# A change to a kernel

A Trainium2 kernel in Tile. Each change is traced through the code before it is run; then its result is given, and at the end why.

## The inputs

From the reference program:

~~~python
D_MODEL = 1024
BATCH = 1
SEQ = 256
DEPTH = 2
N_MIXERS = 2
A_CONFIGS = ((128, 1), (512, 4), (2048, 16))
A_GROUPS = len(A_CONFIGS)
A_HEADS = 16
A_HEAD_DIM = D_MODEL // A_HEADS
A_WIDTH = A_HEADS * A_HEAD_DIM
N_BUCKETS = 32
MAX_DISTANCE = 2048
B_HEADS = 4
B_DK = D_MODEL // 2 // B_HEADS
B_DV = D_MODEL // B_HEADS
B_QK = B_HEADS * B_DK
B_V = B_HEADS * B_DV
B_GATE_RANK = 16
B_TAU = 16.0
B_CHUNK = 64
B_IN = 2 * B_QK + B_V + B_GATE_RANK + B_V
D_FF = 2816
CONV_W = 3
EPS = 1e-6
NEG_INF = -1e30
N_A = (DEPTH + 1) // 2
N_B = DEPTH // 2
kernel_name = "hybrid_dilated_gla_convffn"
_drawn_inputs = setup_inputs
def setup_inputs(seed: int = 0) -> dict:
    key = jax.random.key(seed)
    ks = jax.random.split(key, 24)
    f32 = jnp.float32
    nrm = lambda k, shape, s: jax.random.normal(k, shape, f32) * s
    D = D_MODEL
    return {
        "x": nrm(ks[0], (BATCH, SEQ, D), 1.0),
        "c": nrm(ks[1], (BATCH, D), 1.0),
        "w_in_a": nrm(ks[2], (N_A, D, A_GROUPS * 3 * A_WIDTH), D ** -0.5),
        "w_out_a": nrm(ks[3], (N_A, A_WIDTH, D), A_WIDTH ** -0.5),
        "rel_bias": nrm(ks[4], (N_BUCKETS, A_GROUPS * A_HEADS), 0.5),
        "w_in_b": nrm(ks[5], (N_B, D, B_IN), D ** -0.5),
        "w_gate_b": nrm(ks[6], (N_B, B_GATE_RANK, B_QK), B_GATE_RANK ** -0.5),
        "b_gate_b": nrm(ks[7], (N_B, B_QK), 0.1),
        "gnorm_b": 1.0 + nrm(ks[8], (N_B, B_DV), 0.02),
        "w_out_b": nrm(ks[9], (N_B, B_V, D), B_V ** -0.5),
        "norm_mix": 1.0 + nrm(ks[10], (DEPTH, D), 0.02),
        "norm_ffn": 1.0 + nrm(ks[11], (DEPTH, D), 0.02),
        "w_ada": nrm(ks[12], (DEPTH, D, 6 * D), 0.5 * D ** -0.5),
        "b_ada": nrm(ks[13], (DEPTH, 6 * D), 0.02),
        "w_up": nrm(ks[14], (DEPTH, D, 2 * D_FF), D ** -0.5),
        "conv_w": nrm(ks[15], (DEPTH, CONV_W, 2 * D_FF), CONV_W ** -0.5),
        "conv_b": nrm(ks[16], (DEPTH, 2 * D_FF), 0.02),
        "w_down": nrm(ks[17], (DEPTH, D_FF, D), D_FF ** -0.5),
        "norm_final": 1.0 + nrm(ks[18], (D,), 0.02),
    }
def setup_inputs(seed=0):
    import zlib
    import numpy as np
    out = dict(_drawn_inputs(seed))
    spreads = {}
    factors = {'b_gate_b': 6.001,
     'gnorm_b': 8.0,
     'norm_mix': 6.756,
     'norm_ffn': 6.659,
     'conv_b': 6.834,
     'norm_final': 2.894}
    for name, (base, spread) in spreads.items():
        noise = np.random.default_rng([zlib.crc32(name.encode()), seed]).standard_normal(out[name].shape)
        drawn = base * np.exp(spread * noise) if base else spread * noise
        out[name] = __import__('jax').numpy.asarray(drawn.astype(out[name].dtype))
    for name, factor in factors.items():
        out[name] = (out[name] * factor).astype(out[name].dtype)
    return out
~~~

## The kernel

This version passes the check below.

~~~python
import math
from contextlib import ExitStack
import numpy as np
import concourse.bass as bass
import concourse.tile as tile
from concourse import mybir
from concourse.masks import make_identity
from concourse._compat import with_exitstack
F32 = mybir.dt.float32
F32R = mybir.dt.float32r
U32 = mybir.dt.uint32
AF = mybir.ActivationFunctionType
ALU = mybir.AluOpType
P = 128
D = 1024
T = 256
KT = D // P
E = 64
NPAIR = 8
NG = 3
FF = 2816
NFF = FF // P
NH_B = 4
CH = 64
EPS = 1e-6
NEG = -1e30
CONFIGS = ((128, 1), (512, 4), (2048, 16))
N_BUCKETS = 32
MAX_DISTANCE = 2048
BROW = 384
C_BADA = 0
C_NMIX = C_BADA + 96
C_NFFN = C_NMIX + 16
C_NFIN = C_NFFN + 16
C_CW = C_NFIN + 8
C_CB = C_CW + 2 * 3 * 44
C_BG = C_CB + 2 * 44
C_GN = C_BG + 4
C_END = C_GN + 2
ADA_ORDER = [x for kt in range(KT) for x in ((0, kt), (1, kt))]
ADA_ORDER += [(2, kt) for kt in range(KT)]
ADA_ORDER += [x for kt in range(KT) for x in ((3, kt), (4, kt))]
ADA_ORDER += [(5, kt) for kt in range(KT)]
@with_exitstack
def trunk(ctx: ExitStack, tc: tile.TileContext, I, out):
    nc = tc.nc
    PSUM = bass.MemoryType.PSUM
    const = ctx.enter_context(tc.tile_pool(name="const", bufs=1))
    state = ctx.enter_context(tc.tile_pool(name="state", bufs=1))
    wraw = ctx.enter_context(tc.tile_pool(name="wraw", bufs=4))
    wspl = ctx.enter_context(tc.tile_pool(name="wspl", bufs=3))
    tmp = ctx.enter_context(tc.tile_pool(name="tmp", bufs=3))
    psum = ctx.enter_context(tc.tile_pool(name="psum", bufs=8, space=PSUM))
    dram = ctx.enter_context(tc.tile_pool(name="dram", bufs=1, space=bass.MemoryType.DRAM))
    def bank(name="ps"):
        return psum.tile([P, 512], F32, tag="ps", name=name)
    mm = nc.tensor.matmul
    tb_pool = tc.tile_pool(name="tab", bufs=1)
    tb = tb_pool.__enter__()
    c_row = tb.tile([1, D], F32, name="c_row")
    nc.sync.dma_start(c_row, I["c"])
    small = const.tile([P, C_END], F32, name="small")
    nc.sync.dma_start(small, I["small"])
    def col(at):
        return small[:, at : at + 1]
    ones_row = const.tile([1, P], F32, name="ones_row")
    nc.vector.memset(ones_row, 1.0)
    ones_d = const.tile([P, P], F32, name="ones_d")
    nc.vector.memset(ones_d, 1.0 / D)
    ones_v = const.tile([P, P], F32, name="ones_v")
    nc.vector.memset(ones_v, 1.0 / 256)
    eps = const.tile([P, 1], F32, name="eps")
    nc.vector.memset(eps, EPS)
    ident = const.tile([P, P], F32, name="ident")
    make_identity(nc, ident)
    c_bc = const.tile([P, D], F32, name="c_bc")
    for n in range(2):
        ps = bank()
        mm(ps, ones_row, c_row[:, 512 * n : 512 * n + 512], start=True, stop=True)
        nc.scalar.activation(c_bc[:, 512 * n : 512 * n + 512], ps, AF.Silu)
    mod = {}
    def ada_chunk(l, n):
        raw = wraw.tile([P, 2048], F32, tag="raw", name="ada_raw")
        nc.sync.dma_start(raw, I["w_ada"][l, n])
        for s in range(2):
            piece, kt = ADA_ORDER[2 * n + s]
            dot = tmp.tile([P, 1], F32, tag="dot", name="dot", bufs=4)
            junk = tmp.tile([P, D], F32, tag="junk", name="junk", bufs=1)
            nc.vector.tensor_tensor_reduce(
                junk, raw[:, D * s : D * s + D], c_bc,
                op0=ALU.mult, op1=ALU.add, scale=1.0, scalar=0.0, accum_out=dot,
            )
            m = state.tile([P, 1], F32, tag=f"mod{l}{piece}{kt}", name="mod")
            b = col(C_BADA + 48 * l + 8 * piece + kt)
            if piece in (1, 4):
                g = col((C_NMIX if piece == 1 else C_NFFN) + 8 * l + kt)
                sc = tmp.tile([P, 1], F32, tag="sc", name="sc", bufs=4)
                nc.vector.tensor_scalar(sc, dot, b, 1.0, op0=ALU.add, op1=ALU.add)
                nc.vector.tensor_tensor(m, sc, g, op=ALU.mult)
            else:
                nc.vector.tensor_tensor(m, dot, b, op=ALU.add)
            mod[l, piece, kt] = m
    def split(src, n):
        raw = wraw.tile([P, 2048], F32, tag="raw", name="raw")
        nc.sync.dma_start(raw[:, :n], src)
        hi = wspl.tile([P, 2048], F32R, tag="whi", name="whi")
        lo = wspl.tile([P, 2048], F32R, tag="wlo", name="wlo")
        nc.scalar.copy(hi[:, :n], raw[:, :n])
        nc.vector.tensor_tensor(lo[:, :n], raw[:, :n], hi[:, :n].bitcast(F32), op=ALU.subtract)
        return hi, lo
    def mm3(ps, a, b, start, stop):
        mm(ps, a[0], b[0], start=start, stop=False)
        mm(ps, a[0], b[1], start=False, stop=False)
        mm(ps, a[1], b[0], start=False, stop=stop)
    x = []
    for kt in range(KT):
        x.append(state.tile([P, T], F32, tag=f"x{kt}", name="x"))
    def hpart(name, dt, n=KT):
        return [state.tile([P, T], dt, tag=f"{name}{k}", name=name) for k in range(n)]
    def rstd_of(acc, ones):
        ps = bank("ms")
        mm(ps[:, :T], ones, acc, start=True, stop=True)
        ln = tmp.tile([P, T], F32, tag="ln", name="ln", bufs=2)
        nc.scalar.activation(ln, ps[:, :T], AF.Ln, bias=eps[:, 0:1])
        r = tmp.tile([P, T], F32, tag="rstd", name="rstd", bufs=2)
        nc.scalar.activation(r, ln, AF.Exp, scale=-0.5)
        return r
    sumsq = [None]
    def add_square(kt):
        sq = tmp.tile([P, T], F32, tag="sq", name="sq")
        nc.scalar.activation(sq, x[kt], AF.Square)
        if kt == 0:
            sumsq[0] = sq
        else:
            acc = tmp.tile([P, T], F32, tag="sqacc", name="sqacc")
            nc.vector.tensor_tensor(acc, sumsq[0], sq, op=ALU.add)
            sumsq[0] = acc
    h_hi, h_lo = hpart("hhi", F32R), hpart("hlo", F32R)
    def normed(l, sub, h_32=None):
        r = rstd_of(sumsq[0], ones_d)
        for kt in range(KT):
            xr = tmp.tile([P, T], F32, tag="xr", name="xr")
            a, sh = mod[l, 3 * sub + 1, kt], mod[l, 3 * sub, kt]
            nc.vector.scalar_tensor_tensor(xr, x[kt], a[:, 0:1], r, op0=ALU.mult, op1=ALU.mult)
            nc.scalar.activation(h_hi[kt], xr, AF.Identity, bias=sh[:, 0:1])
            nc.vector.scalar_tensor_tensor(
                h_lo[kt], xr, sh[:, 0:1], h_hi[kt].bitcast(F32), op0=ALU.add, op1=ALU.subtract
            )
            if h_32 is not None:
                nc.scalar.activation(h_32[kt], xr, AF.Identity, bias=sh[:, 0:1])
        return [(h_hi[kt], h_lo[kt]) for kt in range(KT)]
    def residual(l, sub, kt, ps):
        g = mod[l, 3 * sub + 2, kt]
        nc.vector.scalar_tensor_tensor(x[kt], ps, g[:, 0:1], x[kt], op0=ALU.mult, op1=ALU.add)
    def parts(w, at, n=P):
        return w[0][:, at : at + n], w[1][:, at : at + n]
    tab = tb.tile([33, 48], F32, name="tab")
    nc.sync.dma_start(tab[:32, :], I["rel_bias"])
    nc.vector.memset(tab[32:33, :], 1.0)
    oh = tb.tile([33, NG * BROW], F32, name="oh")
    nc.sync.dma_start(oh, I["onehot"])
    rows = tb.tile([16, NG, BROW], F32, name="rows")
    for g in range(NG):
        ps = bank()
        mm(ps[:16, :BROW], tab[:, 16 * g : 16 * g + 16], oh[:, BROW * g : BROW * g + BROW],
           start=True, stop=True)
        nc.vector.tensor_copy(rows[:, g], ps[:16, :BROW])
    rows_d = dram.tile([16, NG, BROW], F32, name="rows_d")
    nc.sync.dma_start(rows_d, rows)
    tb_pool.__exit__(None, None, None)
    at_pool = tc.tile_pool(name="att", bufs=2)
    att = at_pool.__enter__()
    def load_bias(u):
        b = att.tile([P, 2, NG, T], F32, tag="bias", name="bias")
        r = rows_d[:, :, :]
        for hh in range(2):
            src = bass.AP(r.tensor, r.offset + (2 * u + hh) * NG * BROW, [[1, P], [BROW, NG], [1, T]])
            nc.sync.dma_start(b[:, hh], src)
        return b
    for kt in range(KT):
        nc.sync.dma_start(x[kt], I["xT"][kt])
    for kt in range(KT):
        add_square(kt)
    w0 = []
    for kt in range(KT):
        ada_chunk(0, kt)
        w0.append(split(I["wqkv0"][kt], 1152))
    h = normed(0, 0)
    o_hi, o_lo = [], []
    rest = [(0, n) for n in range(8, 24)] + [(1, n) for n in range(24)]
    def backwards(ap):
        *rest, (fs, fn) = ap.ap
        return bass.AP(ap.tensor, ap.offset + fs * (fn - 1), [*rest, [-fs, fn]])
    def attend(u, q, k, v, bias):
        p_t = []
        for hh in range(2):
            e = slice(E * hh, E * hh + E)
            s1, s2, s0 = bank("s1"), bank("s2"), bank("s0")
            for g in range(NG):
                d = s1[:, T * g : T * g + T] if g < 2 else s2[:, :T]
                mm(d, q[g][e, P:T], k[g][e, :], start=True, stop=True)
            for g in range(NG):
                mm(s0[:, P * g : P * g + P], q[g][e, 0:P], k[g][e, 0:P], start=True, stop=True)
            b = bias[:, hh]
            p1 = att.tile([P, NG, T], F32, tag="p1", name="p1")
            p0 = att.tile([P, NG, P], F32, tag="p0", name="p0")
            m = tmp.tile([P, 8], F32, tag="m", name="m")
            ttr = nc.vector.tensor_tensor_reduce
            ttr(p1[:, 0:2, :], s1.rearrange("p (a b) -> p a b", a=2), backwards(b[:, 0:2, :]),
                op0=ALU.add, op1=ALU.max, scale=1.0, scalar=-3e38, accum_out=m[:, 0:1])
            ttr(p1[:, 2, :], s2[:, :T], backwards(b[:, 2, :]),
                op0=ALU.add, op1=ALU.max, scale=1.0, scalar=m[:, 0:1], accum_out=m[:, 1:2])
            ttr(p0, s0[:, : NG * P].rearrange("p (a b) -> p a b", a=NG), backwards(b[:, :, 0:P]),
                op0=ALU.add, op1=ALU.max, scale=1.0, scalar=-3e38, accum_out=m[:, 2:3])
            nc.vector.tensor_scalar(m[:, 3:5], m[:, 1:3], -1.0, None, op0=ALU.mult)
            nc.scalar.activation(p1, p1, AF.Exp, bias=m[:, 3:4], accum_out=m[:, 5:6])
            nc.scalar.activation(p0, p0, AF.Exp, bias=m[:, 4:5], accum_out=m[:, 6:7])
            rd = tmp.tile([P, 2], F32, tag="rd", name="rd")
            nc.vector.reciprocal(rd, m[:, 5:7])
            nc.vector.tensor_scalar(p1, p1, rd[:, 0:1], None, op0=ALU.mult)
            nc.vector.tensor_scalar(p0, p0, rd[:, 1:2], None, op0=ALU.mult)
            pt0 = att.tile([P, NG, T], F32, tag="pt0", name="pt0")
            pt1 = att.tile([P, NG, P], F32, tag="pt1", name="pt1")
            t0, t1, t2 = bank("t0"), bank("t1"), bank("t2")
            for g in range(NG):
                d = t0[:, T * g : T * g + T] if g < 2 else t1[:, :T]
                nc.tensor.transpose(d[:, 0:P], p0[:, g, :], ident)
                nc.tensor.transpose(d[:, P:T], p1[:, g, 0:P], ident)
                nc.tensor.transpose(t2[:, P * g : P * g + P], p1[:, g, P:T], ident)
            nc.scalar.copy(pt0[:, 0:2, :].rearrange("p a b -> p (a b)"), t0)
            nc.vector.tensor_copy(pt0[:, 2, :], t1[:, :T])
            nc.vector.tensor_copy(pt1.rearrange("p a b -> p (a b)"), t2[:, : NG * P])
            p_t.append((pt0, pt1))
        po = bank("po")
        for g in range(NG):
            for hh in range(2):
                mm(po[E * hh : E * hh + E, :T], v[0][:, P * g + E * hh : P * g + E * hh + E],
                   p_t[hh][0][:, g, :], start=(g == 0), stop=False)
        for g in range(NG):
            for hh in range(2):
                mm(po[E * hh : E * hh + E, P:T], v[1][:, P * g + E * hh : P * g + E * hh + E],
                   p_t[hh][1][:, g, :], start=False, stop=(g == NG - 1))
        hi = att.tile([P, T], F32R, tag=f"ohi{u}", name="ohi", bufs=1)
        lo = att.tile([P, T], F32R, tag=f"olo{u}", name="olo", bufs=1)
        nc.scalar.copy(hi, po[:, :T])
        nc.vector.tensor_tensor(lo, po[:, :T], hi.bitcast(F32), op=ALU.subtract)
        o_hi.append(hi)
        o_lo.append(lo)
    for u in range(NPAIR):
        bias = load_bias(u)
        q = [att.tile([P, T], F32, tag=f"q{g}", name="q") for g in range(NG)]
        k = [att.tile([P, T], F32, tag=f"k{g}", name="k") for g in range(NG)]
        v = [att.tile([P, NG * P], F32, tag=f"v{t}", name="v") for t in range(2)]
        if u == 0:
            pqk = [bank("pqk") for _ in range(2 * NG)]
            pv = [bank("pv") for _ in range(2)]
            for kt in range(KT):
                s, e = kt == 0, kt == KT - 1
                for i in range(2 * NG):
                    mm3(pqk[i][:, :T], parts(w0[kt], P * i), h[kt], s, e)
                wv = parts(w0[kt], 6 * P, NG * P)
                for t in range(2):
                    ht = [y[:, P * t : P * t + P] for y in h[kt]]
                    mm3(pv[t][:, : NG * P], ht, wv, s, e)
            for g in range(NG):
                nc.scalar.mul(q[g], pqk[2 * g][:, :T], 0.125)
                nc.vector.tensor_copy(k[g], pqk[2 * g + 1][:, :T])
        else:
            for g in range(NG):
                w = split(I["wqk"][u - 1, g], 2048)
                pq, pk = bank("pq"), bank("pk")
                for kt in range(KT):
                    s, e = kt == 0, kt == KT - 1
                    mm3(pq[:, :T], parts(w, 2 * P * kt), h[kt], s, e)
                    mm3(pk[:, :T], parts(w, 2 * P * kt + P), h[kt], s, e)
                nc.scalar.mul(q[g], pq[:, :T], 0.125)
                nc.vector.tensor_copy(k[g], pk[:, :T])
            pv = [bank("pv") for _ in range(2)]
            for half in range(2):
                w = split(I["wv"][u - 1, half], 1536)
                for k4 in range(4):
                    kt = 4 * half + k4
                    wv = parts(w, 384 * k4, 384)
                    for t in range(2):
                        ht = [y[:, P * t : P * t + P] for y in h[kt]]
                        mm3(pv[t][:, :384], ht, wv, kt == 0, kt == KT - 1)
        nc.scalar.copy(v[0], pv[0][:, :384])
        nc.vector.tensor_copy(v[1], pv[1][:, :384])
        attend(u, q, k, v, bias)
        for n in range(5 * u, 5 * u + 5):
            ada_chunk(*rest[n])
    o = list(zip(o_hi, o_lo))
    def project(src, o, l, sub):
        for n in range(4):
            w = split(src[n], 2048)
            for i in range(2):
                ps = bank("py")
                for kt in range(KT):
                    mm3(ps[:, :T], parts(w, 2 * P * kt + P * i), o[kt], kt == 0, kt == KT - 1)
                residual(l, sub, 2 * n + i, ps[:, :T])
                add_square(2 * n + i)
    project(I["w_out_a"], o, 0, 0)
    at_pool.__exit__(None, None, None)
    def ffn(l):
        h = normed(l, 1)
        with tc.tile_pool(name=f"ffn{l}", bufs=2) as pool:
            g_hi = [pool.tile([P, T], F32R, tag=f"ghi{i}", name="ghi", bufs=1) for i in range(NFF)]
            g_lo = [pool.tile([P, T], F32R, tag=f"glo{i}", name="glo", bufs=1) for i in range(NFF)]
            for i in range(NFF):
                w = split(I["w_up"][l, i], 2048)
                pu = [bank("pa"), bank("pb")]
                for kt in range(KT):
                    for s in range(2):
                        mm3(pu[s][:, :T], parts(w, 2 * P * kt + P * s), h[kt], kt == 0, kt == KT - 1)
                ab = []
                for s in range(2):
                    f = i + NFF * s
                    cw = [col(C_CW + 132 * l + 44 * j + f) for j in range(3)]
                    r = pool.tile([P, T], F32, tag=f"r{s}", name="r")
                    u = pu[s]
                    nc.scalar.activation(r, u[:, :T], AF.Identity, scale=cw[2], bias=col(C_CB + 44 * l + f))
                    nc.vector.scalar_tensor_tensor(r[:, 1:T], u[:, 0 : T - 1], cw[1], r[:, 1:T],
                                                   op0=ALU.mult, op1=ALU.add)
                    nc.vector.scalar_tensor_tensor(r[:, 2:T], u[:, 0 : T - 2], cw[0], r[:, 2:T],
                                                   op0=ALU.mult, op1=ALU.add)
                    ab.append(r)
                sa = pool.tile([P, T], F32, tag="sa", name="sa")
                nc.scalar.activation(sa, ab[0], AF.Silu)
                g32 = pool.tile([P, T], F32, tag="g32", name="g32")
                nc.vector.tensor_tensor(g32, sa, ab[1], op=ALU.mult)
                nc.scalar.copy(g_hi[i], g32)
                nc.vector.tensor_tensor(g_lo[i], g32, g_hi[i].bitcast(F32), op=ALU.subtract)
            for f in range(KT):
                ps = bank("pd")
                for half in range(2):
                    w = split(I["w_down"][l, f, half], 11 * P)
                    for j in range(11):
                        i = 11 * half + j
                        mm3(ps[:, :T], parts(w, P * j), (g_hi[i], g_lo[i]), i == 0, i == NFF - 1)
                residual(l, 1, f, ps[:, :T])
                add_square(f)
    ffn(0)
    gl_pool = tc.tile_pool(name="gla", bufs=1)
    gla = gl_pool.__enter__()
    h_32 = [gla.tile([P, T], F32, tag=f"ohi{k}", name="h32", bufs=1) for k in range(KT)]
    h = normed(1, 0, h_32)
    def gt(shape, name, dt=F32, bufs=1, tag=None):
        return gla.tile(shape, dt, tag=tag or name, name=name, bufs=bufs)
    causal = gt([P, P], "causal")
    nc.sync.dma_start(causal, I["causal"])
    w_gl = gt([P, KT * 16], "w_gl")
    nc.sync.dma_start(w_gl, I["w_glr"])
    w_g = gt([16, 512], "w_g")
    nc.sync.dma_start(w_g, I["w_gate"])
    ps = bank("glr")
    for kt in range(KT):
        mm(ps[:16, :T], w_gl[:, 16 * kt : 16 * kt + 16], h_32[kt], start=kt == 0, stop=kt == KT - 1)
    glr = gt([16, T], "glr")
    nc.vector.tensor_copy(glr, ps[:16, :T])
    nbg = gt([P, NH_B], "nbg")
    nc.vector.tensor_scalar(nbg, small[:, C_BG : C_BG + 4], -1.0, None, op0=ALU.mult)
    nz = gt([P, NH_B * T], "nz", tag="A")
    for hd in range(NH_B):
        ps = bank("z")
        mm(ps[:, :T], w_g[:, P * hd : P * hd + P], glr, start=True, stop=True)
        nc.scalar.activation(nz[:, T * hd : T * hd + T], ps[:, :T], AF.Identity,
                             scale=-1.0, bias=nbg[:, hd : hd + 1])
    ea = gt([P, NH_B * T], "ea", tag="B")
    nc.scalar.activation(ea, nz, AF.Abs)
    nc.scalar.activation(ea, ea, AF.Exp, scale=-1.0)
    nc.scalar.activation(ea, ea, AF.Ln, bias=1.0)
    sp = gt([P, NH_B * T], "sp", tag="C")
    nc.vector.scalar_tensor_tensor(sp, nz, 0.0, ea, op0=ALU.max, op1=ALU.add)
    keep = gt([P, NH_B * T], "keep", tag="D")
    nc.vector.memset(keep, 1.0)
    nc.vector.memset(keep.rearrange("p (n c) -> p n c", c=CH)[:, :, 0:1], 0.0)
    cs = gt([P, NH_B * T], "cs")
    nc.vector.tensor_tensor_scan(cs, keep, sp, 0.0, op0=ALU.mult, op1=ALU.add)
    cs3 = cs.rearrange("p (n c) -> p n c", c=CH)
    last = cs3[:, :, CH - 1 : CH]
    e_q, e_k, e_d = (gt([P, NH_B * T], n, tag=t) for n, t in (("e_q", "A"), ("e_k", "B"), ("e_d", "D")))
    nc.scalar.activation(e_q, cs, AF.Exp, scale=-1.0 / 16)
    nc.scalar.activation(e_k, cs, AF.Exp, scale=1.0 / 16)
    dl = gt([P, NH_B * T], "dl", tag="C")
    nc.vector.tensor_tensor(dl.rearrange("p (n c) -> p n c", c=CH), cs3,
                            last.to_broadcast([P, NH_B * 4, CH]), op=ALU.subtract)
    nc.scalar.activation(e_d, dl, AF.Exp, scale=1.0 / 16)
    dec = gt([P, NH_B * 4], "dec")
    nc.scalar.activation(dec, last.rearrange("p n c -> p (n c)"), AF.Exp, scale=-1.0 / 16)
    q_t, k_t, k_d = [], [], []
    for hd in range(NH_B):
        w = split(I["w_qk_b"][hd], 2048)
        pq, pk = bank("pq"), bank("pk")
        for kt in range(KT):
            s, e = kt == 0, kt == KT - 1
            mm3(pq[:, :T], parts(w, 2 * P * kt), h[kt], s, e)
            mm3(pk[:, :T], parts(w, 2 * P * kt + P), h[kt], s, e)
        c = slice(T * hd, T * hd + T)
        for lst, ps, ee, scale, nm in ((q_t, pq, e_q, P ** -0.5, "qt"), (k_t, pk, e_k, None, "kt"), (k_d, pk, e_d, None, "kd")):
            t = gt([P, T], f"{nm}{hd}")
            if scale is None:
                nc.vector.tensor_tensor(t, ps[:, :T], ee[:, c], op=ALU.mult)
            else:
                nc.vector.scalar_tensor_tensor(t, ps[:, :T], scale, ee[:, c], op0=ALU.mult, op1=ALU.mult)
            lst.append(t)
    pv = [[bank("pv") for _ in range(2)] for _ in range(2)]
    for n in range(4):
        w = split(I["w_v_b"][n], 2048)
        for i in range(2):
            kt = 2 * n + i
            for t in range(2):
                ht = [y[:, P * t : P * t + P] for y in h[kt]]
                for s in range(2):
                    mm3(pv[t][s], ht, parts(w, D * i + 512 * s, 512), kt == 0, kt == KT - 1)
    v = [gt([P, D], f"v{t}") for t in range(2)]
    for t in range(2):
        nc.scalar.copy(v[t][:, 0:512], pv[t][0])
        nc.vector.tensor_copy(v[t][:, 512:D], pv[t][1])
    r_g = []
    o_ps = []
    o_n = []
    for hd in range(NH_B):
        a_t = []
        ps = bank("a")
        for t in range(2):
            c = slice(P * t, P * t + P)
            mm(ps[:, c], k_t[hd][:, c], q_t[hd][:, c], start=True, stop=True)
            a = gt([P, P], f"a{t}", bufs=2)
            nc.gpsimd.memset(a, 0.0)
            nc.vector.copy_predicated(a, causal.bitcast(U32), ps[:, c])
            a_t.append(a)
        ps = bank("kdt")
        kd = gt([P, T], "kdT", bufs=2)
        for t in range(2):
            c = slice(P * t, P * t + P)
            nc.tensor.transpose(ps[:, c], k_d[hd][:, c], ident)
        nc.vector.tensor_copy(kd, ps[:, :T])
        vh = slice(T * hd, T * hd + T)
        st = []
        for n in range(3):
            t, r = n // 2, slice(CH * (n % 2), CH * (n % 2) + CH)
            ps = bank("kv")
            mm(ps[:, :T], kd[r, P * t : P * t + P], v[t][r, vh], start=True, stop=True)
            s = gt([P, T], f"st{n}")
            if n == 0:
                nc.vector.tensor_copy(s, ps[:, :T])
            else:
                nc.vector.scalar_tensor_tensor(s, st[-1], dec[:, 4 * hd + n : 4 * hd + n + 1], ps[:, :T],
                                               op0=ALU.mult, op1=ALU.add)
            st.append(s)
        po = bank("o")
        for et in range(2):
            ev = slice(T * hd + P * et, T * hd + P * et + P)
            for t in range(2):
                d = po[:, T * et + P * t : T * et + P * t + P]
                mm(d, v[t][:, ev], a_t[t], start=True, stop=False)
                for n in range(2 * t, 2 * t + 2):
                    if n:
                        mm(po[:, T * et + CH * n : T * et + CH * n + CH],
                           st[n - 1][:, P * et : P * et + P], q_t[hd][:, CH * n : CH * n + CH],
                           start=False, stop=(n % 2 == 1))
        sq = gt([P, 2 * T], "osq")
        nc.scalar.activation(sq, po, AF.Square)
        acc = gt([P, T], "oacc")
        nc.vector.tensor_tensor(acc, sq[:, 0:T], sq[:, T : 2 * T], op=ALU.add)
        rr = rstd_of(acc, ones_v)
        if hd % 2 == 0:
            on2 = gt([P, 4, T], "on", tag="DC"[hd // 2])
        on = on2[:, 2 * (hd % 2) : 2 * (hd % 2) + 2, :]
        for et in range(2):
            nc.vector.scalar_tensor_tensor(on[:, et, :], po[:, T * et : T * et + T], col(C_GN + et), rr,
                                           op0=ALU.mult, op1=ALU.mult)
        o_n.append(on)
    for n in range(4):
        w = split(I["w_r_b"][n], 2048)
        pr = [bank("pr"), bank("pr")]
        for kt in range(KT):
            for s in range(2):
                mm3(pr[s][:, :T], parts(w, 2 * P * kt + P * s), h[kt], kt == 0, kt == KT - 1)
        if n % 2 == 0:
            r4 = gt([P, 4, T], "rg", tag="AB"[n // 2])
        for s in range(2):
            r = r4[:, 2 * (n % 2) + s, :]
            nc.scalar.copy(r, pr[s][:, :T])
            r_g.append(r)
    o = []
    for i in range(KT):
        sr = gt([P, T], "sr", bufs=2)
        nc.scalar.activation(sr, r_g[i], AF.Silu)
        og = gt([P, T], "og", bufs=2)
        nc.vector.tensor_tensor(og, o_n[i // 2][:, i % 2, :], sr, op=ALU.mult)
        hi, lo = gt([P, T], f"ohi{i}", F32R), gt([P, T], f"olo{i}", F32R)
        nc.scalar.copy(hi, og)
        nc.vector.tensor_tensor(lo, og, hi.bitcast(F32), op=ALU.subtract)
        o.append((hi, lo))
    project(I["w_out_b"], o, 1, 0)
    gl_pool.__exit__(None, None, None)
    ffn(1)
    r = rstd_of(sumsq[0], ones_d)
    for kt in range(KT):
        y = tmp.tile([P, T], F32, tag="xr", name="y")
        nc.vector.scalar_tensor_tensor(y, x[kt], col(C_NFIN + kt), r, op0=ALU.mult, op1=ALU.mult)
        nc.sync.dma_start(out[kt], y)
def _bias_onehot():
    oh = np.zeros((33, NG, BROW), np.float32)
    dist = np.arange(383) - 127
    exact = N_BUCKETS // 2
    n = np.maximum(dist, exact).astype(np.float32)
    large = exact + (
        np.log(n / np.float32(exact)) / np.float32(math.log(MAX_DISTANCE / exact)) * np.float32(N_BUCKETS - exact)
    ).astype(np.int32)
    bucket = np.where(dist < exact, dist, np.minimum(large, N_BUCKETS - 1))
    for g, (window, dilation) in enumerate(CONFIGS):
        ok = (dist >= 0) & (dist <= window) & (dist % dilation == 0)
        for j in range(383):
            oh[bucket[j] if ok[j] else 32, g, j] = 1.0 if ok[j] else NEG
    return oh.reshape(33, NG * BROW)
def _laid_out(a):
    A = {}
    def vec(v):
        return v.reshape(-1, P).T
    A["c"] = a["c"]
    A["small"] = np.concatenate(
        [vec(a[n]) for n in ("b_ada", "norm_mix", "norm_ffn", "norm_final", "conv_w", "conv_b", "b_gate_b", "gnorm_b")],
        axis=1,
    )
    A["xT"] = a["x"][0].T.reshape(KT, P, T)
    wa = a["w_ada"].reshape(2, D, 6, KT, P)
    wa = np.stack([wa[:, :, p, k, :] for p, k in ADA_ORDER], axis=1)
    A["w_ada"] = wa.reshape(2, 24, 2, D, P).transpose(0, 1, 4, 2, 3).reshape(2, 24, P, 2 * D)
    A["rel_bias"] = a["rel_bias"]
    A["onehot"] = _bias_onehot()
    w = a["w_in_a"][0].reshape(KT, P, NG, 3, NPAIR, P)
    qk = w[:, :, :, 0:2]
    first = np.concatenate([qk[:, :, :, :, 0].reshape(KT, P, 6 * P), w[:, :, :, 2, 0].reshape(KT, P, 3 * P)], axis=2)
    A["wqkv0"] = first
    A["wqk"] = qk[:, :, :, :, 1:].transpose(4, 2, 1, 0, 3, 5).reshape(7, NG, P, 2048)
    A["wv"] = w[:, :, :, 2, 1:].reshape(2, 4, P, NG, 7, P).transpose(4, 0, 2, 1, 3, 5).reshape(7, 2, P, 1536)
    def pairs(w):
        n = w.shape[1] // 256
        return w.reshape(KT, P, n, 256).transpose(2, 1, 0, 3).reshape(n, P, 2048)
    A["w_out_a"] = pairs(a["w_out_a"][0])
    A["w_out_b"] = pairs(a["w_out_b"][0])
    wu = a["w_up"].reshape(2, KT, P, 2, NFF, P)
    A["w_up"] = wu.transpose(0, 4, 2, 1, 3, 5).reshape(2, NFF, P, 2048)
    wd = a["w_down"].reshape(2, 2, 11, P, KT, P)
    A["w_down"] = wd.transpose(0, 4, 1, 3, 2, 5).reshape(2, KT, 2, P, 11 * P)
    wb = a["w_in_b"][0]
    A["w_qk_b"] = wb[:, 0:1024].reshape(KT, P, 2, NH_B, P).transpose(3, 1, 0, 2, 4).reshape(NH_B, P, 2048)
    A["w_v_b"] = wb[:, 1024:2048].reshape(4, 2, P, D).transpose(0, 2, 1, 3).reshape(4, P, 2 * D)
    A["w_glr"] = wb[:, 2048:2064].reshape(KT, P, 16).transpose(1, 0, 2).reshape(P, KT * 16)
    A["w_r_b"] = pairs(wb[:, 2064:])
    A["w_gate"] = a["w_gate_b"][0]
    s, t = np.arange(P)[:, None], np.arange(P)[None, :]
    A["causal"] = ((s // CH == t // CH) & (s <= t)).astype(np.float32)
    return {k: np.ascontiguousarray(v) for k, v in A.items()}
def build(arrays):
    import concourse.bacc as bacc
    nc = bacc.Bacc("TRN2", target_bir_lowering=False, num_devices=1)
    I = {
        k: nc.dram_tensor(f"in_{k}", v.shape, mybir.dt.from_np(v.dtype), kind="ExternalInput").ap()
        for k, v in arrays.items()
    }
    out = nc.dram_tensor("out_y", (KT, P, T), F32, kind="ExternalOutput").ap()
    with tile.TileContext(nc) as tc:
        trunk(tc, I, out)
    return nc
def kernel(**inputs):
    from concourse.bass_utils import run_bass_kernel_spmd
    arrays = _laid_out({k: np.asarray(v) for k, v in inputs.items()})
    nc = build(arrays)
    r = run_bass_kernel_spmd(nc, [{f"in_{k}": v for k, v in arrays.items()}], core_ids=[0])
    y = r.results[0]["out_y"]
    return np.ascontiguousarray(y.reshape(D, T).T.reshape(1, T, D))
~~~

## The check

Each version is built for the chip and then run in the instruction-level simulator with its race detector on. The run must end, and the outputs must be finite and agree with the reference within bounds. A version can fail by a data race, a semaphore race, a deadlock, NaN or inf, wrong values, a read of memory that it has not written, or a refusal by the build. The simulator fills memory that was never written with NaN and refuses most reads of bytes that still belong to an earlier tile. Tile gives a tile its slot at its first write; tiles of one tag take their slots in the order in which the code first writes them, while other ready work may be reordered; a deadlock over slots is found when the kernel is built. The race detector takes semaphore waits and drains, with what follows from them, as order. Queue order serves between TensorE's matmuls and transposes, except in the row-tile case below; on another engine it does not order a compute instruction's write after an earlier compute instruction's read, whatever the distance. It also counts as data races, when nothing orders them, two engines on one PSUM bank and 32-partition quadrant, reads included; two matmuls from different row tiles of one tiling mode into one bank and quadrant; and two Pool instructions in which different Q7 cores both read or both write the same 16 partitions, the cores being counted from each operand's start partition. A wait on an engine's compute instruction covers its earlier compute instructions. Most reads of SBUF or PSUM bytes last written under another tensor's name are refused, padding included.

## Change 1, to the kernel above

~~~diff
--- before.py
+++ after.py
@@ -50,10 +50,10 @@
     wraw = ctx.enter_context(tc.tile_pool(name="wraw", bufs=4))
     wspl = ctx.enter_context(tc.tile_pool(name="wspl", bufs=3))
     tmp = ctx.enter_context(tc.tile_pool(name="tmp", bufs=3))
-    psum = ctx.enter_context(tc.tile_pool(name="psum", bufs=8, space=PSUM))
+    psum = ctx.enter_context(tc.tile_pool(name="psum", bufs=2, space=PSUM))
     dram = ctx.enter_context(tc.tile_pool(name="dram", bufs=1, space=bass.MemoryType.DRAM))
-    def bank(name="ps"):
-        return psum.tile([P, 512], F32, tag="ps", name=name)
+    def bank(name="ps", tag="p"):
+        return psum.tile([P, 512], F32, tag=tag, name=name, bufs={"p": 2, "s": 3, "t": 3}[tag])
     mm = nc.tensor.matmul
     tb_pool = tc.tile_pool(name="tab", bufs=1)
     tb = tb_pool.__enter__()
@@ -195,7 +195,7 @@
         p_t = []
         for hh in range(2):
             e = slice(E * hh, E * hh + E)
-            s1, s2, s0 = bank("s1"), bank("s2"), bank("s0")
+            s1, s2, s0 = bank("s1", "s"), bank("s2", "s"), bank("s0", "s")
             for g in range(NG):
                 d = s1[:, T * g : T * g + T] if g < 2 else s2[:, :T]
                 mm(d, q[g][e, P:T], k[g][e, :], start=True, stop=True)
@@ -221,7 +221,7 @@
             nc.vector.tensor_scalar(p0, p0, rd[:, 1:2], None, op0=ALU.mult)
             pt0 = att.tile([P, NG, T], F32, tag="pt0", name="pt0")
             pt1 = att.tile([P, NG, P], F32, tag="pt1", name="pt1")
-            t0, t1, t2 = bank("t0"), bank("t1"), bank("t2")
+            t0, t1, t2 = bank("t0", "t"), bank("t1", "t"), bank("t2", "t")
             for g in range(NG):
                 d = t0[:, T * g : T * g + T] if g < 2 else t1[:, :T]
                 nc.tensor.transpose(d[:, 0:P], p0[:, g, :], ident)
@@ -231,7 +231,7 @@
             nc.vector.tensor_copy(pt0[:, 2, :], t1[:, :T])
             nc.vector.tensor_copy(pt1.rearrange("p a b -> p (a b)"), t2[:, : NG * P])
             p_t.append((pt0, pt1))
-        po = bank("po")
+        po = bank("po", "t")
         for g in range(NG):
             for hh in range(2):
                 mm(po[E * hh : E * hh + E, :T], v[0][:, P * g + E * hh : P * g + E * hh + E],
@@ -252,8 +252,9 @@
         k = [att.tile([P, T], F32, tag=f"k{g}", name="k") for g in range(NG)]
         v = [att.tile([P, NG * P], F32, tag=f"v{t}", name="v") for t in range(2)]
         if u == 0:
-            pqk = [bank("pqk") for _ in range(2 * NG)]
-            pv = [bank("pv") for _ in range(2)]
+            pqk = [bank("pqk", "s")[:, :] for _ in range(3)]
+            pqk = [b[:, T * i : T * i + T] for b in pqk for i in range(2)]
+            pv = [bank("pv", "p") for _ in range(2)]
             for kt in range(KT):
                 s, e = kt == 0, kt == KT - 1
                 for i in range(2 * NG):
@@ -268,7 +269,8 @@
         else:
             for g in range(NG):
                 w = split(I["wqk"][u - 1, g], 2048)
-                pq, pk = bank("pq"), bank("pk")
+                pqk = bank("pqk")
+                pq, pk = pqk[:, :T], pqk[:, T:]
                 for kt in range(KT):
                     s, e = kt == 0, kt == KT - 1
                     mm3(pq[:, :T], parts(w, 2 * P * kt), h[kt], s, e)
@@ -308,7 +310,8 @@
             g_lo = [pool.tile([P, T], F32R, tag=f"glo{i}", name="glo", bufs=1) for i in range(NFF)]
             for i in range(NFF):
                 w = split(I["w_up"][l, i], 2048)
-                pu = [bank("pa"), bank("pb")]
+                pab = bank("pab")
+                pu = [pab[:, :T], pab[:, T:]]
                 for kt in range(KT):
                     for s in range(2):
                         mm3(pu[s][:, :T], parts(w, 2 * P * kt + P * s), h[kt], kt == 0, kt == KT - 1)
~~~

### Trace

**Step 1. The diff, hunk by hunk.**
- Pool and `bank`: the pool default goes from `bufs=8` to `bufs=2`. The single tag `ps` becomes `p` (2), `s` (3) and `t` (3), and the default tag is `p`.
- `attend`, scores: `s1`, `s2`, `s0` take tag `s`.
- `attend`, transposes: `t0`, `t1`, `t2` take tag `t`.
- `attend`, output: `po` takes tag `t`.
- u = 0: six `pqk` accumulators become halves of three `s` banks, and `pv` takes two `p` banks.
- u > 0: `pq` and `pk` become columns 0:256 and 256:512 of one `p` bank.
- `ffn`: `pa` and `pb` become halves of one `p` bank, `pab`.
- Every `bank(...)` call left untouched now falls under tag `p` with two slots.

**Step 2. Space.** Each tile is `[P, 512]` F32, which is 2048 bytes per partition, one bank. 2 + 3 + 3 = 8 banks, and PSUM has 8 per partition. The allocation fits exactly.

**Step 3. Python of the new names.** In `pqk = [b[:, T * i : T * i + T] for b in pqk for i in range(2)]` the right side iterates over the old list of three before the name is rebound. That gives six views, of columns 0:256 and 256:512. The uses `pqk[i][:, :T]` and `pqk[2 * g + 1][:, :T]` are in range, as are `pu[s][:, :T]` and `pq[:, :T]`. The shapes are legal.

**Step 4. Slots in attention.** Tag `s`: at u = 0 three `pqk` banks are written, then read out by `nc.scalar.mul` and `tensor_copy`. Only then can `attend` write `s1`, `s2`, `s0`, because their matmuls read `q` and `k`. Those three are freed by the `ttr` reads, before the next head needs them. Tag `t`: head 0 takes three and evacuates them by copies; head 1 does the same; `po` then takes a freed slot. Tag `p`: at u = 0 two `pv` banks are held. For u = 1..7 one `pqk` per g is freed by its copies, then two `pv` are held over both halves, with no third `p` tile needed until `v` is copied. No cycle arises here.

**Step 5. Do two accumulation groups in one bank disturb each other?** At u = 1, kt = 0, the order is `mm3(pq..., s=True)`, then `mm3(pk..., s=True)`. The PSUM page of the Trainium skill says a `first_mm` matmul clears the written-bits of the whole 2 KiB bank on the quadrants it writes, data untouched. So the start of `pk` clears the bits of the `pq` columns. At kt = 1, `pq` comes with `start=False` onto clear bits and overwrites: its kt = 0 contribution is lost. Its second and third products of kt = 1 then add normally, and kt = 2..7 add as well. `pq` ends with 7 of 8 terms; `pk` keeps all eight.

The same happens at u = 0 for `pqk[0]`, `pqk[2]`, `pqk[4]`, which are the q of each group, and in `ffn` for `pu[0]`, the half that goes through `Silu`. The lost eighth of a 1024-long contraction is finite but wrong. This is a fault of values, met only when the kernel runs.

**Step 6. The untouched callers of `bank` under tag `p`: which hold more than two?** The calls `ps = bank()` for `c_bc` and `rows`, `ms`, `py`, `pd`, `glr`, `z`, `a`, `kdt` and `kv` hold one each, freed by the read that follows. In the head loop `o` is held while `rstd_of` takes `ms`: two, which fits. The GLA `pq, pk` hold two, and `pr` holds two.

One call holds more: `pv = [[bank("pv") for _ in range(2)] for _ in range(2)]`. That is four full-bank tiles of tag `p`, against two slots.

**Step 7. Running the `pv` loop by hand.** At n = 0, i = 0 (kt = 0), t = 0 writes `pv[0][0]` and `pv[0][1]`, which take both slots once the last `pq`, `pk` are read. Then t = 1 writes `pv[1][0]` for the first time, which needs a third slot. A slot comes free only when `pv[0][0]` or `pv[0][1]` has had its last access. Those are `nc.scalar.copy(v[t][:, 0:512], pv[t][0])` and the matching `tensor_copy`, after kt = 7, i.e. after n = 3.

**Step 8. Can reordering finish t = 0 first?** The matmuls of t = 0 for later kt do not depend on `pv[1][*]`, so a scheduler may take them ahead of the blocked one. They need the weights. Each `w = split(I["w_v_b"][n], 2048)` writes one `whi` and one `wlo` tile, and `wspl` has `bufs=3`. So n = 0, 1, 2 fill the three slots, and n = 3 needs the `whi` of n = 0 released.

That tile is still to be read by the t = 1 matmuls of n = 0, `mm3(pv[t][s], ht, parts(w, ...))`, which write `pv[1][*]` and have no slot. The cycle is: `pv[0][*]` needs the n = 3 weights; the n = 3 weights need the n = 0 weights freed; freeing those needs `pv[1][*]`; `pv[1][*]` needs `pv[0][*]` freed. Reordering does not open it, because first writes within a tag go in code order. The `t` and `s` slots, idle by then, belong to other tags and cannot help.

**Step 9. Bank sharing between engines.** After the change ScalarE reads `pq` and VectorE reads `pk` from the same bank, and likewise with `pab`. Both halves are views of one tile, and Tile orders two engines on one bank within a tensor. The race closes on that tracking.

**Step 10. Weighing.** Two faults stand: the lost kt = 0 terms of step 5, which would give finite wrong outputs at run time, and the slot cycle of steps 7 and 8, which holds on every schedule. A slot deadlock is found when the kernel is built, before any value is computed, so it comes first. The forecast is a deadlock at the four GLA `pv` banks under a two-slot tag.

Verdict before the run: it deadlocks (chance of passing: 2 in 100).

### Result

The version deadlocked.

~~~text
DeadlockException: Deadlock detected!
Tile a0_6735 (needed by I-6736, InstMemset from kernel.py::432) is waiting for a slot of tag 'a0' (without tag= or offset=, a tile's tag is its name) of pool 'gla' (bufs=2); all of that tag's slots are held by a0_6636, a0_6686.
Tile a1_6739 (needed by I-6740, InstMemset from kernel.py::432) is waiting for a slot of tag 'a1' (without tag= or offset=, a tile's tag is its name) of pool 'gla' (bufs=2); all of that tag's slots are held by a1_6640, a1_6690.
Tile whi_6600 (needed by I-6602, InstTensorCopy from kernel.py::108) is waiting for a slot of tag 'whi' (without tag= or offset=, a tile's tag is its name) of pool 'wspl' (bufs=3); all of that tag's slots are held by whi_6510, whi_6540, whi_6570.
Tile pv_6506 (needed by I-6520, InstMatmult from kernel.py::112) is waiting for a slot of tag 'p' of pool 'psum' (bufs=2); all of that tag's slots are held by pv_6504, pv_6505.
Tile raw_7008 (needed by I-7009, InstDMACopy from kernel.py::105) is waiting for a slot of tag 'raw' (without tag= or offset=, a tile's tag is its name) of pool 'wraw' (bufs=4); all of that tag's slots are held by raw_6598, raw_6832, raw_6891, raw_6949.
If the tiles on a line above must be live at the same time, raise bufs= for their tag or give some of them another tag.
  line 574, in kernel: nc = build(arrays)
  line 568, in build: with tile.TileContext(nc) as tc:
~~~

## Trying a fix

Steps 7 and 8 found this: `pv_6506` waits for tag `p` (bufs=2), held by `pv_6504` and `pv_6505`, while `whi_6600` waits on three held slots. Four `pv` banks need idle `s` and `t` slots; step 5's second `start` per shared bank must go too.

~~~diff
--- before.py
+++ after.py
@@ -259,5 +259,5 @@
                 s, e = kt == 0, kt == KT - 1
                 for i in range(2 * NG):
-                    mm3(pqk[i][:, :T], parts(w0[kt], P * i), h[kt], s, e)
+                    mm3(pqk[i][:, :T], parts(w0[kt], P * i), h[kt], s and i % 2 == 0, e)
                 wv = parts(w0[kt], 6 * P, NG * P)
                 for t in range(2):
@@ -275,5 +275,5 @@
                     s, e = kt == 0, kt == KT - 1
                     mm3(pq[:, :T], parts(w, 2 * P * kt), h[kt], s, e)
-                    mm3(pk[:, :T], parts(w, 2 * P * kt + P), h[kt], s, e)
+                    mm3(pk[:, :T], parts(w, 2 * P * kt + P), h[kt], False, e)
                 nc.scalar.mul(q[g], pq[:, :T], 0.125)
                 nc.vector.tensor_copy(k[g], pk[:, :T])
@@ -315,5 +315,5 @@
                 for kt in range(KT):
                     for s in range(2):
-                        mm3(pu[s][:, :T], parts(w, 2 * P * kt + P * s), h[kt], kt == 0, kt == KT - 1)
+                        mm3(pu[s][:, :T], parts(w, 2 * P * kt + P * s), h[kt], kt == 0 and s == 0, kt == KT - 1)
                 ab = []
                 for s in range(2):
@@ -407,5 +407,5 @@
                 nc.vector.scalar_tensor_tensor(t, ps[:, :T], scale, ee[:, c], op0=ALU.mult, op1=ALU.mult)
             lst.append(t)
-    pv = [[bank("pv") for _ in range(2)] for _ in range(2)]
+    pv = [[bank("pv", tg) for _ in range(2)] for tg in ("s", "t")]
     for n in range(4):
         w = split(I["w_v_b"][n], 2048)
~~~

The four `pv` banks take two of three slots in each of `s` and `t`, so no third `p` slot is needed; PSUM stays at eight banks. In a shared bank the first half's start clears all bits, and the second half's first product overwrites on clear bits. This relies on queue order between the two first matmuls, which Tile gives two TensorE instructions on one bank of one tile. Chance of passing: 85 in 100.

The patched version stopped with an error in the simulator.

~~~text
RuntimeError: I-570: start=False matmul into pqk_394 outside an open accumulation group in that PSUM bank (none started, already stopped, or the data belongs to another group): missing start=True?
~~~

### A second try, on top of the first

The slot deadlock is gone: the build finishes and the simulator runs. The first patch fell short on the shared banks: it joined the starts of two halves but left both stops. The likely count is one number per tile and matmul: after `pqk_394`, four more bank tiles reach 398, and each kt has 24 matmuls, so kt=7 begins at 567. 567 to 569 are `pqk[0]`, the last with `stop=True`; I-570 is then the first product of `pqk[1]` in the same bank, with `start=False` into a group already stopped. The `start=False` products of kt=0 passed. A repair must put the stop on the second half's last product only. The `pq`, `pk` lines for u > 0 and the `pu` line in `ffn` carry the same slip.

~~~diff
--- before.py
+++ after.py
@@ -259,5 +259,5 @@
                 s, e = kt == 0, kt == KT - 1
                 for i in range(2 * NG):
-                    mm3(pqk[i][:, :T], parts(w0[kt], P * i), h[kt], s and i % 2 == 0, e)
+                    mm3(pqk[i][:, :T], parts(w0[kt], P * i), h[kt], s and i % 2 == 0, e and i % 2 == 1)
                 wv = parts(w0[kt], 6 * P, NG * P)
                 for t in range(2):
@@ -274,5 +274,5 @@
                 for kt in range(KT):
                     s, e = kt == 0, kt == KT - 1
-                    mm3(pq[:, :T], parts(w, 2 * P * kt), h[kt], s, e)
+                    mm3(pq[:, :T], parts(w, 2 * P * kt), h[kt], s, False)
                     mm3(pk[:, :T], parts(w, 2 * P * kt + P), h[kt], False, e)
                 nc.scalar.mul(q[g], pq[:, :T], 0.125)
@@ -315,5 +315,5 @@
                 for kt in range(KT):
                     for s in range(2):
-                        mm3(pu[s][:, :T], parts(w, 2 * P * kt + P * s), h[kt], kt == 0 and s == 0, kt == KT - 1)
+                        mm3(pu[s][:, :T], parts(w, 2 * P * kt + P * s), h[kt], kt == 0 and s == 0, kt == KT - 1 and s == 1)
                 ab = []
                 for s in range(2):
~~~

Each shared bank now has one start, on the first half's first product, and one stop, on the second half's last, so no product falls outside the group. All reads of either half come after that stop in the code. Slots and the eight banks stay as they are. Both halves lie in one bank of one tile, where Tile gives two TensorE instructions queue order, so the code order holds at the ends of a group. Chance of passing: 88 in 100.

The patched version passed the check.

The run confirms that the patched version builds and passes; it was not run on a chip. The patch cures both faults, with slots for all four `pv` tiles and one start and one stop per pair of halves, and keeps the change's eight-bank split. The `stop` edits answer the simulator: the Trainium skill's PSUM page finds no observable hardware effect of `last_mm`. The three stop edits were tested only together.

## Why change 1 failed

The rule is that a tag's slots must cover the tiles live together, unless the work on one can end before the next needs its slot. The deadlock comes from the GLA `pv` call, which the change left untouched, falling under a two-slot default. Before it, eight slots under one tag covered the four `pv` tiles.

The second fault has its own rule: halves that interleave in one bank on the same quadrants form one group there, started by the first product issued and, for the simulator, stopped by the last. The two heads' halves of `po` in `attend` lie on different quadrants and keep a start each. A later start clears the other half's written-bits, and the simulator refuses a `start=False` product once the bank's group is stopped. Before the change each of these accumulators had its own bank.

On a chip. The build stops while the instructions are being ordered, so no program exists and nothing reaches a chip.

The trace in hindsight. Steps 6 to 8 decided it: they hold, and the run settles that Tile's reordering does not escape the cycle. Step 5's lost terms were never run, because the build stopped first; the rule of the written-bits stands. What step 10 adds, finite wrong outputs at run time, was not tested either. The refusal in the first try came from that patch's own flags, but its message also names data that belongs to another group, so in the check a refusal is likelier than wrong outputs. The trace passed over the `stop` flags, which the change had left on both halves of each shared bank.

To carry over. When a pool is divided into tags with fewer slots, count at every caller, those left on the default tag included, how many tiles are live together, and check whether the ring of weight tiles lets one group finish before the next needs a slot. Where two interleaved accumulations come to share a bank on the same quadrants, give the pair one start, on the first product issued, and, for the simulator, one stop, on the last.
